# A change to a kernel

A Trainium2 kernel in Tile. Each change is traced through the code before it is run; then its result is given, and at the end why.

## The inputs

From the reference program:

~~~python
D_MODEL = 1024
BATCH = 1
SEQ = 512
DEPTH = 2
EPS = 1e-6
CONV_WIDTH = 3
A_HEADS = 8
A_HEAD_DIM = 64
A_WIDTH = A_HEADS * A_HEAD_DIM
POOL_WINDOWS = (2, 4, 8, 16)
B_GROUPS = len(POOL_WINDOWS)
B_GROUP_DIM = 128
B_WIDTH = B_GROUPS * B_GROUP_DIM
EVEN_IN = 3 * A_WIDTH + B_WIDTH
EVEN_MIX = A_WIDTH + B_WIDTH
CHUNK = 128
C_HEADS = 8
C_HEAD_DIM = 128
C_WIDTH = C_HEADS * C_HEAD_DIM
D_FF = 2816
N_EVEN = (DEPTH + 1) // 2
N_ODD = DEPTH // 2
kernel_name = "hybrid_conv_pool_sgu_trunk"
_drawn_inputs = setup_inputs
def setup_inputs(seed: int = 0) -> dict:
    key = jax.random.key(seed)
    ks = jax.random.split(key, 20)
    f32 = jnp.float32
    nrm = lambda k, shape, s: jax.random.normal(k, shape, f32) * s
    return {
        "x": nrm(ks[0], (BATCH, SEQ, D_MODEL), 1.0),
        "norm_mix": 1.0 + nrm(ks[1], (DEPTH, D_MODEL), 0.05),
        "norm_ffn": 1.0 + nrm(ks[2], (DEPTH, D_MODEL), 0.05),
        "final_norm": 1.0 + nrm(ks[3], (D_MODEL,), 0.05),
        "w_in_even": nrm(ks[4], (N_EVEN, D_MODEL, EVEN_IN), D_MODEL ** -0.5),
        "conv_a": nrm(ks[5], (N_EVEN, CONV_WIDTH, A_WIDTH), CONV_WIDTH ** -0.5),
        "w_pool": nrm(ks[6], (N_EVEN, B_GROUPS, B_GROUP_DIM, B_GROUP_DIM), B_GROUP_DIM ** -0.5),
        "pool_scale": 1.0 + nrm(ks[7], (N_EVEN, B_WIDTH), 0.1),
        "w_out_even": nrm(ks[8], (N_EVEN, EVEN_MIX, D_MODEL), EVEN_MIX ** -0.5),
        "w_in_odd": nrm(ks[9], (N_ODD, D_MODEL, 2 * C_WIDTH), D_MODEL ** -0.5),
        "sgu_norm": 1.0 + nrm(ks[10], (N_ODD, C_WIDTH), 0.05),
        "w_spatial": nrm(ks[11], (N_ODD, C_HEADS, CHUNK, CHUNK), CHUNK ** -0.5),
        "b_spatial": 1.0 + nrm(ks[12], (N_ODD, C_HEADS, CHUNK), 0.05),
        "w_out_odd": nrm(ks[13], (N_ODD, C_WIDTH, D_MODEL), C_WIDTH ** -0.5),
        "w_ffn_gate": nrm(ks[14], (DEPTH, D_MODEL, D_FF), D_MODEL ** -0.5),
        "w_ffn_up": nrm(ks[15], (DEPTH, D_MODEL, D_FF), D_MODEL ** -0.5),
        "conv_ffn": nrm(ks[16], (DEPTH, CONV_WIDTH, D_FF), CONV_WIDTH ** -0.5),
        "b_conv_ffn": nrm(ks[17], (DEPTH, D_FF), 0.02),
        "w_ffn_down": nrm(ks[18], (DEPTH, D_FF, D_MODEL), D_FF ** -0.5),
    }
def setup_inputs(seed=0):
    import zlib
    import numpy as np
    out = dict(_drawn_inputs(seed))
    spreads = {}
    factors = {'sgu_norm': 4.152, 'b_spatial': 2.868, 'b_conv_ffn': 5.152}
    for name, (base, spread) in spreads.items():
        noise = np.random.default_rng([zlib.crc32(name.encode()), seed]).standard_normal(out[name].shape)
        drawn = base * np.exp(spread * noise) if base else spread * noise
        out[name] = __import__('jax').numpy.asarray(drawn.astype(out[name].dtype))
    for name, factor in factors.items():
        out[name] = (out[name] * factor).astype(out[name].dtype)
    return out
~~~

## The kernel

This version passes the check below. Parts that the changes do not touch are left out, as marked.

~~~python
from contextlib import ExitStack
import concourse.bass as bass
import concourse.tile as tile
from concourse import mybir
from concourse._compat import with_exitstack
from concourse.masks import make_identity
F32 = mybir.dt.float32
F32R = mybir.dt.float32r
BF16 = mybir.dt.bfloat16
AF = mybir.ActivationFunctionType
ALU = mybir.AluOpType
PSUM = bass.MemoryType.PSUM
P = 128
D = 1024
S = 512
NK = D // P
NT = S // P
FF = 2816
NF = FF // P
EPS = 1e-6
WINDOWS = (2, 4, 8, 16)
PAD = 16
WARM = 8
LINE = 64
@with_exitstack
def tile_trunk(ctx: ExitStack, tc: tile.TileContext, x, norm_mix, norm_ffn, final_norm,
# ... lines 27 to 32 left out
    cp = ctx.enter_context(tc.tile_pool(name="cp", bufs=1))
    wp = ctx.enter_context(tc.tile_pool(name="wp", bufs=1))
    tp = ctx.enter_context(tc.tile_pool(name="tp", bufs=2))
    ps_mm = ctx.enter_context(tc.tile_pool(name="ps_mm", bufs=7, space=PSUM))
    ps_aux = ctx.enter_context(tc.tile_pool(name="ps_aux", bufs=1, space=PSUM))
    def mm_bank(name):
        return ps_mm.tile([P, 512], F32, tag="mm", name=name)
    def aux_bank(name):
        return ps_aux.tile([P, 512], F32, tag="aux", name=name)
    idle = tp.tile([P, 512], BF16, tag="rstd", name="idle")
    nc.vector.memset(idle, 0.0)
    clock = aux_bank("clock")
    for i in range(WARM):
        nc.tensor.matmul(clock, idle[:, :P], idle, start=i == 0, stop=i == WARM - 1)
    ident = cp.tile([P, P], F32, name="ident")
    make_identity(nc, ident)
    small = cp.tile([P, LINE], F32, name="small")
    ones = small[:, :1]
    nc.gpsimd.memset(ones, 1.0)
    ones_r = cp.tile([P, P], F32R, name="ones_r")
    nc.gpsimd.tensor_copy(ones_r, ones.to_broadcast([P, P]))
    def params0():
        return params("0", [
            ("ca", conv_rows(conv_a[0]), 12), ("psc", rows_of(pool_scale[0]), 4),
            ("ffn", rows_of(norm_ffn[0]), NK), ("cf", conv_rows(conv_ffn[0]), 3 * NF),
            ("bf", rows_of(b_conv_ffn[0]), NF)])
    def params1():
        return params("1", [
            ("mix", rows_of(norm_mix[1]), NK), ("bsp", b_spatial[0], NK),
            ("ffn", rows_of(norm_ffn[1]), NK), ("cf", conv_rows(conv_ffn[1]), 3 * NF),
            ("bf", rows_of(b_conv_ffn[1]), NF)])
    inorder = tc.keep_in_program_order
    eps = small[:, 1:2]
    nc.gpsimd.memset(eps, EPS)
    inv_pos = small[:, PAD : 2 * PAD]
    for t in range(PAD):
        nc.gpsimd.memset(inv_pos[:, t : t + 1], 1.0 / (t + 1))
    def params(layer, rows_, queue=nc.sync):
        rows = sum(n for _, _, n in rows_)
        pk = cp.tile([P, P], F32, tag="pk", bufs=1, name=f"pk{layer}")
        at, views = 0, {}
        for key, ap, n in rows_:
            queue.dma_start(pk[at : at + n, :], ap)
            views[key] = at
            at += n
        ps = aux_bank(f"prm_ps{layer}")
        nc.tensor.transpose(ps[:, :rows], pk[:rows, :], ident[:rows, :rows])
        sb = cp.tile([P, P], F32, tag=f"prm{layer}", name=f"prm{layer}")
        nc.vector.tensor_copy(sb[:, :rows], ps[:, :rows])
        def col(key, i):
            return sb[:, views[key] + i : views[key] + i + 1]
        return col
    def rows_of(ap):
        return ap.rearrange("(r p) -> r p", p=P)
    def conv_rows(ap):
        return ap.rearrange("w (r p) -> (w r) p", p=P)
    def fetch(src, a, b, name):
        raw = wp.tile([P, a, b], F32, tag="raw", bufs=4, name=f"raw_{name}")
        nc.sync.dma_start(raw, src)
        return raw, a, b, name
    def weights(src, a, b, name):
        return parts(*fetch(src, a, b, name))
    def summed(raw, a, b, name):
        hi = wp.tile([P, a, b], F32R, tag="whi", bufs=5, name=f"whi_{name}")
        lo = wp.tile([P, a, b], F32R, tag="wlo", bufs=5, name=f"wlo_{name}")
        nc.scalar.activation(lo, raw, AF.Copy, scale=-1.0)
        nc.gpsimd.dma_start(lo, raw, accum_op=ALU.add)
        nc.scalar.activation(hi, raw, AF.Copy)
        return hi, lo
    def parts(raw, a, b, name):
        hi = wp.tile([P, a, b], F32R, tag="whi", bufs=5, name=f"whi_{name}")
        lo = wp.tile([P, a, b], F32R, tag="wlo", bufs=5, name=f"wlo_{name}")
        nc.scalar.activation(hi, raw, AF.Copy)
        nc.vector.tensor_tensor(lo, raw, hi.bitcast(F32), ALU.subtract)
        return hi, lo
    def mm3(ps, lhs, rhs, start, stop):
        nc.tensor.matmul(ps, lhs[0], rhs[0], start=start, stop=False)
        nc.tensor.matmul(ps, lhs[0], rhs[1], start=False, stop=False)
        nc.tensor.matmul(ps, lhs[1], rhs[0], start=False, stop=stop)
    def group(name, outs, ks, lhs, rhs, tail, on_done, before=None, at_end=None):
        banks = {}
        head = len(ks) - tail
        order = [(i, j) for i in range(head) for j in outs]
        order += [(i, j) for j in outs for i in range(head, len(ks))]
        at = -1
        for i, j in order:
            if i > at and before is not None:
                before(ks[i])
            at = max(at, i)
            if j not in banks:
                banks[j] = mm_bank(f"{name}_{j}")
            mm3(banks[j], lhs(ks[i], j), rhs(ks[i], j), i == 0, i == len(ks) - 1)
            if i == len(ks) - 1 and at_end is None:
                on_done(j, banks[j])
        if at_end is not None:
            at_end()
            for j in outs:
                on_done(j, banks[j])
    h = [cp.tile([P, S], F32, tag=f"h{k}", name=f"h{k}") for k in range(NK)]
    hg = [(cp.tile([P, S], F32R, name=f"hgh{k}"), cp.tile([P, S], F32R, name=f"hgl{k}"))
          for k in range(NK)]
    def hg_k(k):
        return hg[k][0], hg[k][1]
    class Norm:
        def __init__(self, name, gain, apart=False):
            self.name, self.gain, self.n, self.apart = name, gain, 0, apart
            self.ssq = tp.tile([P, S], F32, tag="ssq", bufs=1, name=f"ssq_{name}")
        def add(self, k):
            g = self.gain(k)
            nc.scalar.activation(hg[k][0], h[k], AF.Copy, scale=g)
            nc.vector.scalar_tensor_tensor(hg[k][1], h[k], g, hg[k][0].bitcast(F32),
                                           op0=ALU.mult, op1=ALU.subtract)
            self.square(k)
        def square(self, k, order=lambda ins: ins):
            if self.n == 0:
                order(nc.scalar.activation(self.ssq, h[k], AF.Square))
            elif self.n == NK - 1 and self.apart:
                self.last = tp.tile([P, S], F32, tag="last", bufs=1, name=f"last_{self.name}")
                order(nc.scalar.activation(self.last, h[k], AF.Square))
            else:
                sq = tp.tile([P, S], F32, tag="sq", name=f"sq_{self.name}{k}")
                order(nc.scalar.activation(sq, h[k], AF.Square))
                nc.gpsimd.tensor_tensor(self.ssq, self.ssq, sq, ALU.add)
            self.n += 1
        def rstd(self):
            ps = aux_bank(f"ss_{self.name}")
            hi = tp.tile([P, S], F32R, tag="sq", name=f"ssh_{self.name}")
            lo = tp.tile([P, S], F32R, tag="sq", name=f"ssl_{self.name}")
            nc.scalar.activation(hi, self.ssq, AF.Copy)
            nc.vector.tensor_tensor(lo, self.ssq, hi.bitcast(F32), ALU.subtract)
            nc.tensor.matmul(ps, ones_r, hi, start=True, stop=False)
            nc.tensor.matmul(ps, ones_r, lo, start=False, stop=True)
            r = tp.tile([P, S], F32, tag="rstd", name=f"rstd_{self.name}")
            inv_sqrt(r, ps, S, self.name)
            return r
        def rstd_tokens(self):
            ps = aux_bank(f"sst_{self.name}")
            for t in range(NT):
                ts_ = slice(t * P, (t + 1) * P)
                nc.tensor.matmul(ps[:, t : t + 1], self.ssq[:, ts_], ones, start=True, stop=False)
                nc.tensor.matmul(ps[:, t : t + 1], self.last[:, ts_], ones, start=False, stop=True)
            self.cols = inv_sqrt_cols(ps[:, :NT], NT, f"{self.name}t")
        def rstd_spread(self):
            ps = aux_bank(f"ssr_{self.name}")
            for t in range(NT):
                nc.tensor.transpose(ps[:, t * P : (t + 1) * P],
                                    self.cols[:, t : t + 1].to_broadcast([P, P]), ident)
            r = tp.tile([P, S], F32, tag="rstd", name=f"rstd_{self.name}")
            nc.scalar.copy(r, ps)
            return r
        def rstd_cols(self):
            ps = aux_bank(f"ssc_{self.name}")
            for t in range(NT):
                nc.tensor.matmul(ps[:, t : t + 1], self.ssq[:, t * P : (t + 1) * P],
                                 ones, start=True, stop=True)
            return inv_sqrt_cols(ps[:, :NT], NT, f"{self.name}c")
    def work(key, n, name):
        if n == S:
            return tp.tile([P, S], F32, tag="sq", name=f"{key}_{name}")
        return tp.tile([P, LINE], F32, tag=key, bufs=1, name=f"{key}_{name}")[:, :n]
    def newton(ms, n, name, r):
        sd = work("sd", n, name)
        nc.scalar.activation(sd, ms, AF.Sqrt)
        nc.vector.reciprocal(r, sd)
        nc.vector.tensor_tensor(ms, ms, r, ALU.mult)
        nc.vector.scalar_tensor_tensor(ms, ms, -0.5, r, op0=ALU.mult, op1=ALU.mult)
    def inv_sqrt(r, ss, n, name):
        ms = work("ms", n, name)
        nc.vector.tensor_scalar(ms, ss, 1.0 / D, EPS, op0=ALU.mult, op1=ALU.add)
        newton(ms, n, name, r)
        nc.vector.scalar_tensor_tensor(r, ms, 1.5, r, op0=ALU.add, op1=ALU.mult)
    def inv_sqrt_cols(ss, n, name):
        r = tp.tile([P, LINE], F32, tag="rc", name=f"rc_{name}")[:, :n]
        inv_sqrt(r, ss, n, name)
        return r
    def split(pool, src, name, scale=1.0, tag="a", bufs=None):
        hi = pool.tile([P, S], F32R, tag=f"{tag}hi", bufs=bufs, name=f"{name}_hi")
        lo = pool.tile([P, S], F32R, tag=f"{tag}lo", bufs=bufs, name=f"{name}_lo")
        nc.scalar.activation(hi, src, AF.Copy, scale=scale)
        if isinstance(scale, float):
            nc.vector.tensor_tensor(lo, src, hi.bitcast(F32), ALU.subtract)
        else:
            nc.vector.scalar_tensor_tensor(lo, src, scale, hi.bitcast(F32),
                                           op0=ALU.mult, op1=ALU.subtract)
        return hi, lo
    def conv3(dst, src, w0, w1, w2):
        nc.vector.tensor_scalar_mul(dst, src[:, 0:S], w0)
        nc.vector.scalar_tensor_tensor(dst, src[:, 1 : S + 1], w1, dst, op0=ALU.mult, op1=ALU.add)
        nc.vector.scalar_tensor_tensor(dst, src[:, 2 : S + 2], w2, dst, op0=ALU.mult, op1=ALU.add)
    NPADDED = 3
    ROW = S + PAD
    rows3 = cp.tile([P, NPADDED * ROW + PAD], F32, name="rows3")
    padded = [rows3[:, i * ROW : i * ROW + S + 2] for i in range(NPADDED)]
    for t in padded:
        nc.gpsimd.memset(t[:, 0:2], 0.0)
    turn = [0]
    def padded_tile():
        turn[0] += 1
        return padded[turn[0] % NPADDED]
    def project(name, w, acts, ks, norm, before=None):
        for gi in range(2):
            c0 = gi * 512
            chunks = {}
            for i in range(0, len(ks), 2):
                k0 = min(ks[i], ks[i + 1])
                hi, lo = weights(
                    w[k0 * P : (k0 + 2) * P, c0 : c0 + 512].rearrange("(k p) c -> p k c", p=P),
                    2, 512, f"{name}_{gi}_{k0}")
                chunks[k0], chunks[k0 + 1] = (hi, lo, 0), (hi, lo, 1)
            def lhs(k, j):
                hi, lo, n = chunks[k]
                cs = slice(j * P, (j + 1) * P)
                return hi[:, n, cs], lo[:, n, cs]
            def done(j, ps):
                k = gi * 4 + j
                nc.vector.tensor_tensor(h[k], ps, h[k], ALU.add)
                if norm is not None:
                    norm.add(k)
            group(f"{name}{gi}", range(4), ks, lhs, lambda k, j: acts[k], 4, done,
                  before if gi == 0 else None)
    prm0 = prm1 = None
    def in_fetch(name, w, c0, k, n):
        return fetch(w[k * P : (k + n) * P, c0 : c0 + 512].rearrange("(k p) c -> p k c", p=P),
                     n, 512, f"{name}_{k}")
    def in_parts(chunks, k, raw):
        hi, lo = parts(*raw)
        for i in range(raw[1]):
            chunks[k + i] = hi[:, i, :], lo[:, i, :]
    def in_group(name, w, c0, lhs_is_weight, on_done, tail, chunks=None, before=None):
        if chunks is None:
            chunks = {}
            for k in range(0, NK, 2):
                in_parts(chunks, k, in_fetch(name, w, c0, k, 2))
        def wt(k, j):
            cs = slice(j * P, (j + 1) * P)
            return chunks[k][0][:, cs], chunks[k][1][:, cs]
        def wt_wide(k, j):
            return chunks[k]
        def tokens(k, j):
            cs = slice(j * P, (j + 1) * P)
            return hg[k][0][:, cs], hg[k][1][:, cs]
        if lhs_is_weight:
            group(name, range(4), list(range(NK)), wt, lambda k, j: hg_k(k), tail, on_done, before)
        else:
            group(name, range(4), list(range(NK)), tokens, wt_wide, tail, on_done, before)
    def mixer0():
        nonlocal prm0
        w = w_in_even[0]
        with tc.tile_pool(name="m0", bufs=1) as mp:
            prm_mix = params("mix", [("mix", rows_of(norm_mix[0]), NK)], nc.scalar)
            norm = Norm("m0", lambda k: prm_mix("mix", k))
            zchunks = {}
            xt = {}
            def load(k, n):
                t = mp.tile([P, NT, n * P], F32, tag="four", bufs=5, name=f"xt{k}")
                nc.sync.dma_start(
                    t, x[:, k * P : (k + n) * P].rearrange("(t p) d -> p t d", p=P))
                for i in range(n):
                    xt[k + i] = t[:, :, i * P : (i + 1) * P]
                raws[k] = in_fetch("z", w, 1536, k, n)
            raws = {}
            for k, n in ((0, 1), (1, 1), (2, 2), (4, 2)):
                load(k, n)
            def turn(k):
                ps = mm_bank(f"xt_ps{k}")
                for t in range(NT):
                    nc.tensor.transpose(ps[:, t * P : (t + 1) * P], xt[k][:, t, :], ident)
                if k in raws:
                    raw, a, b, name = raws.pop(k)
                    hi = wp.tile([P, a, b], F32R, tag="whi", bufs=5, name=f"whi_{name}")
                    lo = wp.tile([P, a, b], F32R, tag="wlo", bufs=5, name=f"wlo_{name}")
                    for i in range(a):
                        zchunks[k + i] = hi[:, i, :], lo[:, i, :], raw[:, i, :]
                whi, wlo, wraw = zchunks[k]
                inorder(nc.scalar.activation(whi, wraw, AF.Copy))
                inorder(nc.vector.tensor_copy(h[k], ps))
                g = prm_mix("mix", k)
                inorder(nc.scalar.activation(hg[k][0], h[k], AF.Copy, scale=g))
                inorder(nc.vector.tensor_tensor(wlo, wraw, whi.bitcast(F32), ALU.subtract))
                inorder(nc.vector.scalar_tensor_tensor(
                    hg[k][1], h[k], g, hg[k][0].bitcast(F32), op0=ALU.mult, op1=ALU.subtract))
                norm.square(k, inorder)
                if k == 0:
                    load(6, 2)
            def ahead(k):
                for i in (0, 1) if k == 0 else (k + 1,):
                    if i < NK:
                        turn(i)
            W = S + PAD
            mix = {}
            pooled = {}
            rstd = [None]
            def z_done(g, ps):
                if rstd[0] is None:
                    rstd[0] = norm.rstd()
                win = WINDOWS[g]
                z = mp.tile([P, S + LINE], F32, tag="z", bufs=2, name=f"z{g}")[:, :W]
                nc.gpsimd.memset(z[:, :PAD], 0.0)
                nc.scalar.copy(z[:, PAD:], ps)
                nc.vector.tensor_tensor(z[:, PAD:], z[:, PAD:], rstd[0], ALU.mult)
                s, step = z, 1
                while step < win:
                    s2 = mp.tile([P, S + LINE], F32, tag="zs", bufs=3, name=f"zs{g}_{step}")[:, :W]
                    lo_c = 2 * step - 1
                    nc.vector.tensor_tensor(s2[:, lo_c:], s[:, lo_c:], s[:, lo_c - step : W - step],
                                            ALU.add)
                    s, step = s2, 2 * step
                pl = mp.tile([P, S], F32, tag="pl", bufs=2, name=f"pl{g}")
                nc.vector.scalar_tensor_tensor(pl, s[:, PAD:], 1.0 / win, z[:, PAD:],
                                               op0=ALU.mult, op1=ALU.subtract)
                e = win - 1
                nc.vector.tensor_tensor(pl[:, :e], s[:, PAD : PAD + e], inv_pos[:, :e], ALU.mult)
                nc.vector.tensor_tensor(pl[:, :e], pl[:, :e], z[:, PAD : PAD + e], ALU.subtract)
                pooled[g] = split(mp, pl, f"pl{g}", tag="mix", bufs=8)
            in_group("z", w, 1536, True, z_done, 2, zchunks, ahead)
            prm0 = params0()
            wpl = mp.tile([P, 4, P], F32, name="wpl")
            nc.sync.dma_start(wpl, w_pool[0].rearrange("g c d -> c g d"))
            wpl_hi = mp.tile([P, 4, P], F32R, name="wpl_hi")
            wpl_lo = mp.tile([P, 4, P], F32R, name="wpl_lo")
            nc.scalar.activation(wpl_hi, wpl, AF.Copy)
            nc.vector.tensor_tensor(wpl_lo, wpl, wpl_hi.bitcast(F32), ALU.subtract)
            ac = {}
            def c_done(j, ps):
                if j % 2 == 0:
                    ac["pair"] = mp.tile([P, 2, S], F32, tag="four", bufs=5, name=f"ac{j}")
                t = ac["pair"][:, j % 2, :]
                nc.vector.tensor_tensor(t, ps, rstd[0], ALU.mult)
                nc.gpsimd.tensor_tensor(t, t, rstd[0], ALU.mult)
                ac[j] = t
            in_group("ac", w, 512, True, c_done, 4)
            cv = {}
            def v_done(j, ps):
                p = padded_tile()
                nc.vector.tensor_tensor(p[:, 2:], ps, ac[j], ALU.mult)
                if j % 2 == 0:
                    cv["pair"] = mp.tile([P, 2, S], F32, tag="four", bufs=5, name=f"cv{j}")
                t = cv["pair"][:, j % 2, :]
                conv3(t, p, *(prm0("ca", 4 * i + j) for i in range(3)))
                nc.gpsimd.tensor_tensor(t, t, rstd[0], ALU.mult)
                cv[j] = t
            in_group("av", w, 1024, True, v_done, 4)
            for g in range(4):
                ps = mm_bank(f"pm{g}")
                mm3(ps, (wpl_hi[:, g, :], wpl_lo[:, g, :]), pooled[g], True, True)
                mix[4 + g] = split(mp, ps, f"yb{g}", scale=prm0("psc", g), tag="mix", bufs=8)
            def b_done(j, ps):
                nc.vector.tensor_tensor(cv[j], ps, cv[j], ALU.mult)
                mix[j] = split(mp, cv[j], f"ya{j}", tag="mix", bufs=8)
            in_group("ab", w, 0, True, b_done, 4)
            nxt = Norm("f0", lambda k: prm0("ffn", k), apart=True)
            project("oe", w_out_even[0], mix, [4, 5, 6, 7, 0, 1, 2, 3], nxt)
            return nxt
    PARTS = ((0, 6), (6, 12), (12, 18), (18, 22))
    HALF = S // 2
    NP = NK // 2
    PAIRS = [k for i in range(NP) for k in (i, i + NP)]
    def ffn_weights(layer, f, order):
        cs = slice(f * P, (f + 2) * P)
        return {(key, half): fetch(
            (w_ffn_gate if key == "g" else w_ffn_up)[layer][half * 512 : (half + 1) * 512, cs]
            .rearrange("(k p) c -> p k c", p=P), 4, 256, f"{key}{layer}_{f}_{half}")
            for key, half in order}
    class Ffn:
        def __init__(self, layer, prm, norm, ap, sums):
            self.layer, self.prm, self.ap, self.acts = layer, prm, ap, {}
            self.norm, self.sums = norm, sums
            self.t23, self.t41 = {}, {}
        def conv(self, t, ft):
            ap, prm, n = self.ap, self.prm, f"{self.layer}_{ft}"
            c = ap.tile([P, S], F32, tag="c", bufs=2, name=f"c{n}")
            nc.scalar.activation(c, t[:, 0:S], AF.Copy, scale=prm("cf", ft))
            for i in (1, 2):
                nc.vector.scalar_tensor_tensor(c, t[:, i : S + i], prm("cf", i * NF + ft), c,
                                               op0=ALU.mult, op1=ALU.add)
            return c
        def silu(self, c, ft):
            s = self.ap.tile([P, S], F32, tag="s", bufs=3, name=f"s{self.layer}_{ft}")
            nc.scalar.activation(s, c, AF.Silu, bias=self.prm("bf", ft))
            return s
        def act(self, ft, s):
            self.acts[ft] = split(self.ap, s, f"a{self.layer}_{ft}", tag="a", bufs=6)
        def pair_weights(self, f, order, by_dma=""):
            ch = {}
            for key, half in order:
                name = f"{key}{self.layer}_{f}_{half}"
                raw = wp.tile([P, 4, 2 * P], F32, tag="raw", bufs=4, name=f"raw_{name}")
                w = (w_ffn_gate if key == "g" else w_ffn_up)[self.layer][:, f * P : (f + 2) * P]
                w = w.rearrange("(h k p) c -> p h k c", h=2, p=P)
                for h_ in range(2):
                    nc.sync.dma_start(raw.rearrange("p (k h) c -> p h k c", h=2)[:, h_],
                                      w[:, h_, 2 * half : 2 * half + 2])
                ch[key, half] = (summed if key in by_dma else parts)(raw, 4, 2 * P, name)
            return ch
        def direct(self, f, normed, sets, ch, before=lambda i, j: None):
            layer = self.layer
            banks = {}
            for js in sets:
                for i, k in enumerate(PAIRS):
                    for j in js:
# ... lines 433 to 435 left out
                        if j not in banks:
                            banks[j] = mm_bank(f"gu{layer}_{f}_{j}")
                        mm3(banks[j], (hi[:, i % 4, c], lo[:, i % 4, c]), hg_k(k),
                            i == 0, i == NK - 1)
            def evacuate():
                r = self.r
                gates = []
                for j in range(2):
                    t = padded_tile()
                    if normed:
                        nc.scalar.copy(t[:, 2:], banks[j])
                    else:
                        nc.vector.tensor_tensor(t[:, 2:], banks[j], r, ALU.mult)
                    s = self.silu(self.conv(t, f + j), f + j)
                    if not normed:
                        nc.gpsimd.tensor_tensor(s, s, r, ALU.mult)
                    gates.append(s)
                for j, s in enumerate(gates):
# ... lines 454 to 456 left out
        def normalize(self, kp):
            n, r = f"{self.layer}_{kp}", self.r
            x = self.ap.tile([P, 2, S], F32, tag="sum", bufs=3, name=f"x{n}")
            for i, k in enumerate((kp, kp + NP)):
                nc.vector.scalar_tensor_tensor(x[:, i, :], h[k], self.prm("ffn", k), r,
                                               op0=ALU.mult, op1=ALU.mult)
            def halves(dst, src):
                nc.scalar.activation(dst[0], src, AF.Copy)
                nc.vector.tensor_tensor(dst[1], src, dst[0].bitcast(F32), ALU.subtract)
            halves(hg[kp], x[:, 0, :])
            halves(hg[kp + NP], x[:, 1, :])
            b11, b12 = x[:, 0, :HALF], x[:, 0, HALF:]
            b21, b22 = x[:, 1, :HALF], x[:, 1, HALF:]
            t = self.ap.tile([P, 4, HALF], F32, tag="sum", bufs=3, name=f"t{n}")
            nc.vector.tensor_tensor(t[:, 1, :], b22, b12, ALU.subtract)
            nc.vector.tensor_tensor(t[:, 0, :], t[:, 1, :], b11, ALU.add)
            nc.vector.tensor_tensor(t[:, 3, :], b12, b11, ALU.subtract)
            nc.vector.tensor_tensor(t[:, 2, :], b21, t[:, 0, :], ALU.subtract)
            self.t23[kp] = self.sums(kp)
            t41 = self.ap.tile([P, 2, 2, HALF], F32R, name=f"t41_{n}")
            self.t41[kp] = t41[:, 0], t41[:, 1]
            for (hi, lo), src in ((self.t23[kp], t[:, :2, :]), (self.t41[kp], t[:, 2:, :])):
                if kp < 2:
                    halves((hi, lo), src)
                    continue
                nc.scalar.activation(lo, src, AF.Copy, scale=-1.0)
                nc.gpsimd.dma_start(lo, src, accum_op=ALU.add)
                nc.scalar.activation(hi, src, AF.Copy)
        def moving(self, product, kp):
            if product in (1, 2, 3):
                k = kp if product == 1 else kp + NP
                c = slice(HALF, S) if product == 3 else slice(0, HALF)
                return hg[k][0][:, c], hg[k][1][:, c]
            if product in (6, 7):
                return tuple(t[:, product - 6, :] for t in self.t23[kp])
            return tuple(t[:, {4: 0, 5: 1}[product], :] for t in self.t41[kp])
        def seven(self, f):
            layer, ap, n = self.layer, self.ap, f"{self.layer}_{f}"
            raws = ffn_weights(layer, f, [(key, half) for key in "ug" for half in range(2)])
            r0, r1 = raws["u", 0][0], raws["u", 1][0]
            stat = {}
            def pair(name):
                return [wp.tile([P, 2, 4, P], F32R, tag=f"w{x}", bufs=5, name=f"w{x}_{name}_{n}")
                        for x in ("hi", "lo")]
            def halves(hi, lo, src):
                nc.scalar.activation(hi, src, AF.Copy)
                nc.vector.tensor_tensor(lo, src, hi.bitcast(F32), ALU.subtract)
            def put(product, hi_lo, i):
                stat[product] = hi_lo[0][:, i], hi_lo[1][:, i]
            w = pair("a11")
            halves(w[0][:, 0], w[1][:, 0], r0[:, :, :P])
            put(1, w, 0)
            gate = [parts(*raws["g", 0])]
            s23 = ap.tile([P, 2, 4, P], F32, tag="sum", bufs=3, name=f"s23_{n}")
            s14 = ap.tile([P, 2, 4, P], F32, tag="sum", bufs=3, name=f"s14_{n}")
            nc.vector.tensor_tensor(s14[:, 0], r0[:, :, P:], r1[:, :, P:], ALU.add)
            nc.vector.tensor_tensor(s23[:, 0], s14[:, 0], r0[:, :, :P], ALU.subtract)
            nc.vector.tensor_tensor(s23[:, 1], r0[:, :, :P], r0[:, :, P:], ALU.subtract)
            w = pair("s23")
            halves(*w, s23)
            put(6, w, 0)
            put(7, w, 1)
            gate.append(parts(*raws["g", 1]))
            nc.vector.tensor_tensor(s14[:, 1], r1[:, :, :P], s23[:, 0], ALU.subtract)
            w = pair("s14")
            halves(*w, s14)
# ... lines 523 to 528 left out
            BANK = {1: "a", 6: "a", 7: "a", 4: "a", 5: "e", 3: "e", 2: "b"}
            banks, opened = {}, set()
            def multiply(product):
# ... lines 532 to 536 left out
                for kp in range(NP):
                    b_hi, b_lo = self.moving(product, kp)
                    a_hi, a_lo = hi[:, kp, :], lo[:, kp, :]
                    for l, r, end in ((a_hi, b_hi, False), (a_hi, b_lo, False),
                                      (a_lo, b_hi, kp == NP - 1)):
                        nc.tensor.matmul(ps, l, r, start=at not in opened, stop=end,
                                         skip_group_check=True)
                        opened.add(at)
                return ps
            def gates(half):
                for k in PAIRS[half * 4 : half * 4 + 4]:
                    for j in range(2):
                        if j not in banks:
                            banks[j] = mm_bank(f"g{j}{n}")
                        hi, lo = gate[k // 4]
                        c = slice(j * P, (j + 1) * P)
                        mm3(banks[j], (hi[:, k % 4, c], lo[:, k % 4, c]), hg_k(k),
                            k == PAIRS[0], k == PAIRS[-1])
            kept = ap.tile([P, 3, HALF], F32, tag="kept", bufs=1, name=f"kept{n}")
            def keep(i, ps):
                nc.scalar.copy(kept[:, i, :], ps)
            def add(i, ps):
                nc.vector.tensor_tensor(kept[:, i, :], ps, kept[:, i, :], ALU.add)
# ... lines 560 to 582 left out
            self.act(f, s[0])
        def hidden(self, f, before=lambda i, j: None):
            if f == 0:
                def first(i, j):
                    before(i, j)
                    if (i, j) == (1, 0):
                        self.norm.rstd_tokens()
                    elif (i, j) == (2, 2):
                        self.r = self.norm.rstd_spread()
# ... lines 592 to 601 left out
    def ffn0(norm):
        nonlocal prm1
        with tc.tile_pool(name="f0", bufs=1) as ap:
            def sums(kp):
                return [ap.tile([P, 2, HALF], F32R, name=f"t23{i}_{kp}") for i in "hl"]
# ... lines 607 to 616 left out
    def mixer1(norm):
        w = w_in_odd[0]
        with tc.tile_pool(name="m1", bufs=1) as mp:
            g_bc = mp.tile([P, 1, D], F32, name="g_bc")
            nc.scalar.dma_start(g_bc, sgu_norm.rearrange("(o l) d -> o l d", o=1)
                                .to_broadcast([P, 1, D]))
            ws = mp.tile([P, NK, P], F32, tag="v", bufs=4, name="ws")
# ... lines 624 to 626 left out
            wsT_hi = mp.tile([P, NK, P], F32R, name="wsT_hi")
            wsT_lo = mp.tile([P, NK, P], F32R, name="wsT_lo")
# ... lines 629 to 638 left out
            def r_of(t):
                if not rcol:
                    rcol.append(norm.rstd_cols())
                return rcol[0][:, t : t + 1]
            v = [mp.tile([P, D], F32, tag="v", bufs=4, name=f"v{t}") for t in range(NT)]
            ssv = mp.tile([P, 4, PAD], F32, name="ssv")[:, :, :NT]
            def v_done(half):
                def done(t, ps):
                    dst = v[t][:, half * 512 : (half + 1) * 512]
                    nc.scalar.activation(dst, ps, AF.Gelu, scale=r_of(t))
                    sq = tp.tile([P, S], F32, tag="sq", name=f"sqv{half}_{t}")
                    nc.scalar.activation(sq, dst, AF.Square, accum_out=ssv[:, half, t : t + 1])
                return done
# ... lines 652 to 656 left out
            for half in range(2):
                hi = mp.tile([P, NT, S], F32R, tag="vn", bufs=4, name=f"vnh{half}")
                lo = mp.tile([P, NT, S], F32R, tag="vn", bufs=4, name=f"vnl{half}")
# ... lines 660 to 667 left out
            def u_done(half):
                u[half] = mp.tile([P, NT, S], F32, tag="u", bufs=2, name=f"u{half}")
                def done(t, ps):
                    nc.scalar.activation(u[half][:, t, :], ps, AF.Gelu, scale=r_of(t))
                return done
            def by_chunk(ap):
                return ap.rearrange("p (n c) -> p n c", c=P)
            def spatial(j):
                ps = mm_bank(f"sp{j}")
                cs = slice(j % 4 * P, (j % 4 + 1) * P)
                mm3(ps, (wsT_hi[:, j, :], wsT_lo[:, j, :]),
                    (vn[j // 4][0][:, :, cs], vn[j // 4][1][:, :, cs]), True, True)
                if j % 2 == 0:
                    gt["pair"] = mp.tile([P, 2, S], F32, tag="v", bufs=4, name=f"gt{j}")
                g = by_chunk(gt["pair"][:, j % 2, :])
                nc.vector.tensor_tensor(
                    g, by_chunk(ps),
                    g_bc[:, :, j * P : (j + 1) * P].to_broadcast([P, NT, P]), ALU.mult)
                gt[j] = g
            def gated(j):
                nc.vector.scalar_tensor_tensor(
                    gt[j], gt[j], prm1("bsp", j), u[j // 4][:, :, j % 4 * P : (j % 4 + 1) * P],
                    op0=ALU.add, op1=ALU.mult)
            def turned(j):
                half, i = j // 4, j % 4
                if i == 0:
                    mix["t", half] = [mp.tile([P, 4, S], F32R, tag="vn", bufs=4,
                                              name=f"mx{half}_{n}") for n in range(2)]
                ps = mm_bank(f"mT{j}")
                for t in range(NT):
                    nc.tensor.transpose(ps[:, t * P : (t + 1) * P], gt[j][:, t, :], ident)
                hi, lo = (x[:, i, :] for x in mix["t", half])
                nc.scalar.activation(hi, ps, AF.Copy)
                nc.vector.tensor_tensor(lo, ps, hi.bitcast(F32), ALU.subtract)
                mix[j] = hi, lo
# ... lines 703 to 707 left out
            def first_half(k):
                if 2 <= k < 6:
                    turned(k - 2)
# ... lines 711 to 713 left out
            def second_half(k):
                if 1 <= k < 4:
                    for j in ((4,), (5,), (6, 7))[k - 1]:
                        turned(j)
# ... lines 718 to 720 left out
    def ffn1(norm):
        with tc.tile_pool(name="f1", bufs=1) as ap:
            def sums(kp):
                return [cp.tile([P, 2, HALF], F32R, tag=f"h{k}", name=f"t23_{k}")
                        for k in (kp, kp + NP)]
            ffn = Ffn(1, prm1, norm, ap, sums)
            acts = ffn.acts
            y = [ap.tile([P, D], F32, name=f"y{t}") for t in range(NT)]
            ssf = ap.tile([P, NT, PAD], F32, name="ssf")[:, :, :2]
            def turn_residual(t, half):
                ps = mm_bank(f"hT{t}_{half}")
                for i in range(4):
                    nc.tensor.transpose(ps[:, i * P : (i + 1) * P],
                                        h[half * 4 + i][:, t * P : (t + 1) * P], ident)
                nc.scalar.copy(y[t][:, half * 512 : (half + 1) * 512], ps)
            def before(i, j):
                if i < 2:
                    turn_residual(j, i)
            for a, b in PARTS:
                for f in range(a, b, 2):
                    ffn.hidden(f, before=before)
                last = b == NF
                if last:
                    fin = wp.tile([P, D], F32, tag="raw", bufs=4, name="fin")
                    nc.scalar.dma_start(
                        fin, final_norm.rearrange("(o d) -> o d", o=1).to_broadcast([P, D]))
                    root = small[:, 2:3]
                    nc.scalar.activation(root, eps, AF.Sqrt)
                ch = {}
                for ft in range(a, b):
                    ch[ft] = weights(w_ffn_down[1][ft * P : (ft + 1) * P, :]
                                     .rearrange("(k p) c -> p k c", p=P), 1, D, f"dn1_{ft}")
                def lhs(ft, j):
                    ts_ = slice((j // 2) * P, (j // 2 + 1) * P)
                    return acts[ft][0][:, ts_], acts[ft][1][:, ts_]
                def rhs(ft, j):
                    c = slice((j % 2) * 512, (j % 2 + 1) * 512)
                    return ch[ft][0][:, 0, c], ch[ft][1][:, 0, c]
                yf = {}
                def done(j, ps):
                    t, half = j // 2, j % 2
                    dst = y[t][:, half * 512 : (half + 1) * 512]
                    nc.vector.tensor_tensor(dst, ps, dst, ALU.add)
                    if not last:
                        return
                    sq = tp.tile([P, S], F32, tag="sq", name=f"sqf{j}")
                    ss = ssf[:, t, half : half + 1]
                    nc.scalar.activation(sq, dst, AF.Square, accum_out=ss)
                    yf[half] = ap.tile([P, S], F32, tag="s", bufs=3, name=f"yf{j}")
                    nc.vector.tensor_tensor(yf[half], dst, fin[:, half * 512 : (half + 1) * 512],
# ... lines 771 to 776 left out
                    r = tp.tile([P, LINE], F32, tag="rc", name=f"rc_fin{t}")[:, :1]
                    newton(ms, 1, f"fin{t}", r)
                    nc.vector.tensor_scalar(ms, ms, 1.5, None, op0=ALU.add)
                    for c in range(2):
                        cs = slice(c * 512, (c + 1) * 512)
                        nc.vector.tensor_scalar(y[t][:, cs], yf[c], r, ms,
                                                op0=ALU.mult, op1=ALU.mult)
                        nc.sync.dma_start(out[t * P : (t + 1) * P, cs], y[t][:, cs])
                group8(f"dn{a}", list(range(a, b)), lhs, rhs, 4, done)
    def group8(name, ks, lhs, rhs, tail, on_done):
        banks = {}
        head = len(ks) - tail
        order = [(i, j) for i in range(head) for j in range(8)]
        order += [(i, j) for j in range(8) for i in range(head, len(ks))]
        for i, j in order:
            if j not in banks:
                banks[j] = mm_bank(f"{name}_{j}") if j < 7 else aux_bank(f"{name}_{j}")
            mm3(banks[j], lhs(ks[i], j), rhs(ks[i], j), i == 0, i == len(ks) - 1)
            if i == len(ks) - 1:
                on_done(j, banks[j])
    n = mixer0()
# ... lines 798 to 800 left out
_INS = ["x", "norm_mix", "norm_ffn", "final_norm", "w_in_even", "conv_a", "w_pool", "pool_scale",
        "w_out_even", "w_in_odd", "sgu_norm", "w_spatial", "b_spatial", "w_out_odd", "w_ffn_gate",
        "w_ffn_up", "conv_ffn", "b_conv_ffn", "w_ffn_down"]
_OUTS = [((1, 512, 1024), "float32")]
def kernel(**inputs):
# ... lines 806 to 809 left out
    from concourse.bass_utils import run_bass_kernel_spmd as _run
    nc = _bacc.Bacc("TRN2", target_bir_lowering=False, num_devices=1)
    arrays, args = {}, []
    for name in _INS:
        a = _np.ascontiguousarray(inputs[name])
        arrays[f"in_{name}_dram"] = a
        args.append(nc.dram_tensor(f"in_{name}_dram", a.shape, _mybir.dt.from_np(a.dtype),
                                   kind="ExternalInput").ap())
    for i, (shape, dtype) in enumerate(_OUTS):
        dt = _mybir.dt.from_np(_np.dtype(dtype))
        args.append(nc.dram_tensor(f"out_{i}_dram", shape, dt, kind="ExternalOutput").ap())
# ... lines 821 to 825 left out
~~~

## The check

Each version is built for the chip and then run in the instruction-level simulator with its race detector on. The run must end, and the outputs must be finite and agree with the reference within bounds. A version can fail by a data race, a semaphore race, a deadlock, NaN or inf, wrong values, a read of memory that it has not written, or a refusal by the build. The simulator fills memory that was never written with NaN and refuses most reads of bytes that still belong to an earlier tile. Tile gives a tile its slot at its first write; tiles of one tag take their slots in the order in which the code first writes them, while other ready work may be reordered; a deadlock over slots is found when the kernel is built.

## Change 1, to the kernel above

~~~diff
--- before.py
+++ after.py
@@ -49,8 +49,6 @@
     small = cp.tile([P, LINE], F32, name="small")
     ones = small[:, :1]
     nc.gpsimd.memset(ones, 1.0)
-    ones_r = cp.tile([P, P], F32R, name="ones_r")
-    nc.gpsimd.tensor_copy(ones_r, ones.to_broadcast([P, P]))
     def params0():
         return params("0", [
             ("ca", conv_rows(conv_a[0]), 12), ("psc", rows_of(pool_scale[0]), 4),
@@ -77,7 +75,7 @@
             at += n
         ps = aux_bank(f"prm_ps{layer}")
         nc.tensor.transpose(ps[:, :rows], pk[:rows, :], ident[:rows, :rows])
-        sb = cp.tile([P, P], F32, tag=f"prm{layer}", name=f"prm{layer}")
+        sb = cp.tile([P, P], F32, tag="prm0" if layer == "0" else "prm1", name=f"prm{layer}")
         nc.vector.tensor_copy(sb[:, :rows], ps[:, :rows])
         def col(key, i):
             return sb[:, views[key] + i : views[key] + i + 1]
@@ -93,15 +91,15 @@
     def weights(src, a, b, name):
         return parts(*fetch(src, a, b, name))
     def summed(raw, a, b, name):
-        hi = wp.tile([P, a, b], F32R, tag="whi", bufs=5, name=f"whi_{name}")
-        lo = wp.tile([P, a, b], F32R, tag="wlo", bufs=5, name=f"wlo_{name}")
+        hi = wp.tile([P, a, b], F32R, tag="whi", bufs=6, name=f"whi_{name}")
+        lo = wp.tile([P, a, b], F32R, tag="wlo", bufs=6, name=f"wlo_{name}")
         nc.scalar.activation(lo, raw, AF.Copy, scale=-1.0)
         nc.gpsimd.dma_start(lo, raw, accum_op=ALU.add)
         nc.scalar.activation(hi, raw, AF.Copy)
         return hi, lo
     def parts(raw, a, b, name):
-        hi = wp.tile([P, a, b], F32R, tag="whi", bufs=5, name=f"whi_{name}")
-        lo = wp.tile([P, a, b], F32R, tag="wlo", bufs=5, name=f"wlo_{name}")
+        hi = wp.tile([P, a, b], F32R, tag="whi", bufs=6, name=f"whi_{name}")
+        lo = wp.tile([P, a, b], F32R, tag="wlo", bufs=6, name=f"wlo_{name}")
         nc.scalar.activation(hi, raw, AF.Copy)
         nc.vector.tensor_tensor(lo, raw, hi.bitcast(F32), ALU.subtract)
         return hi, lo
@@ -111,7 +109,7 @@
         nc.tensor.matmul(ps, lhs[1], rhs[0], start=False, stop=stop)
     def group(name, outs, ks, lhs, rhs, tail, on_done, before=None, at_end=None):
         banks = {}
-        head = len(ks) - tail
+        head = max(0, len(ks) - tail)
         order = [(i, j) for i in range(head) for j in outs]
         order += [(i, j) for j in outs for i in range(head, len(ks))]
         at = -1
@@ -147,24 +145,13 @@
             if self.n == 0:
                 order(nc.scalar.activation(self.ssq, h[k], AF.Square))
             elif self.n == NK - 1 and self.apart:
-                self.last = tp.tile([P, S], F32, tag="last", bufs=1, name=f"last_{self.name}")
+                self.last = tp.tile([P, S], F32, tag="rstd", name=f"last_{self.name}")
                 order(nc.scalar.activation(self.last, h[k], AF.Square))
             else:
                 sq = tp.tile([P, S], F32, tag="sq", name=f"sq_{self.name}{k}")
                 order(nc.scalar.activation(sq, h[k], AF.Square))
                 nc.gpsimd.tensor_tensor(self.ssq, self.ssq, sq, ALU.add)
             self.n += 1
-        def rstd(self):
-            ps = aux_bank(f"ss_{self.name}")
-            hi = tp.tile([P, S], F32R, tag="sq", name=f"ssh_{self.name}")
-            lo = tp.tile([P, S], F32R, tag="sq", name=f"ssl_{self.name}")
-            nc.scalar.activation(hi, self.ssq, AF.Copy)
-            nc.vector.tensor_tensor(lo, self.ssq, hi.bitcast(F32), ALU.subtract)
-            nc.tensor.matmul(ps, ones_r, hi, start=True, stop=False)
-            nc.tensor.matmul(ps, ones_r, lo, start=False, stop=True)
-            r = tp.tile([P, S], F32, tag="rstd", name=f"rstd_{self.name}")
-            inv_sqrt(r, ps, S, self.name)
-            return r
         def rstd_tokens(self):
             ps = aux_bank(f"sst_{self.name}")
             for t in range(NT):
@@ -280,7 +267,7 @@
         w = w_in_even[0]
         with tc.tile_pool(name="m0", bufs=1) as mp:
             prm_mix = params("mix", [("mix", rows_of(norm_mix[0]), NK)], nc.scalar)
-            norm = Norm("m0", lambda k: prm_mix("mix", k))
+            norm = Norm("m0", lambda k: prm_mix("mix", k), apart=True)
             zchunks = {}
             xt = {}
             def load(k, n):
@@ -299,8 +286,8 @@
                     nc.tensor.transpose(ps[:, t * P : (t + 1) * P], xt[k][:, t, :], ident)
                 if k in raws:
                     raw, a, b, name = raws.pop(k)
-                    hi = wp.tile([P, a, b], F32R, tag="whi", bufs=5, name=f"whi_{name}")
-                    lo = wp.tile([P, a, b], F32R, tag="wlo", bufs=5, name=f"wlo_{name}")
+                    hi = wp.tile([P, a, b], F32R, tag="whi", bufs=6, name=f"whi_{name}")
+                    lo = wp.tile([P, a, b], F32R, tag="wlo", bufs=6, name=f"wlo_{name}")
                     for i in range(a):
                         zchunks[k + i] = hi[:, i, :], lo[:, i, :], raw[:, i, :]
                 whi, wlo, wraw = zchunks[k]
@@ -322,13 +309,23 @@
             mix = {}
             pooled = {}
             rstd = [None]
+            zs = {}
+            def z_copy(g, ps):
+                zs[g] = mp.tile([P, S + LINE], F32, tag="z", bufs=2, name=f"z{g}")[:, :W]
+                nc.gpsimd.memset(zs[g][:, :PAD], 0.0)
+                nc.scalar.copy(zs[g][:, PAD:], ps)
             def z_done(g, ps):
-                if rstd[0] is None:
-                    rstd[0] = norm.rstd()
-                win = WINDOWS[g]
-                z = mp.tile([P, S + LINE], F32, tag="z", bufs=2, name=f"z{g}")[:, :W]
-                nc.gpsimd.memset(z[:, :PAD], 0.0)
-                nc.scalar.copy(z[:, PAD:], ps)
+                if g == 0:
+                    norm.rstd_tokens()
+                elif g == 2:
+                    rstd[0] = norm.rstd_spread()
+                    z_pool(0)
+                    z_pool(1)
+                z_copy(g, ps)
+                if g > 1:
+                    z_pool(g)
+            def z_pool(g):
+                win, z = WINDOWS[g], zs[g]
                 nc.vector.tensor_tensor(z[:, PAD:], z[:, PAD:], rstd[0], ALU.mult)
                 s, step = z, 1
                 while step < win:
@@ -383,7 +380,7 @@
             nxt = Norm("f0", lambda k: prm0("ffn", k), apart=True)
             project("oe", w_out_even[0], mix, [4, 5, 6, 7, 0, 1, 2, 3], nxt)
             return nxt
-    PARTS = ((0, 6), (6, 12), (12, 18), (18, 22))
+    PARTS = ((0, 2), (2, 6), (6, 10), (10, 14), (14, 18), (18, 22))
     HALF = S // 2
     NP = NK // 2
     PAIRS = [k for i in range(NP) for k in (i, i + NP)]
@@ -411,7 +408,7 @@
             nc.scalar.activation(s, c, AF.Silu, bias=self.prm("bf", ft))
             return s
         def act(self, ft, s):
-            self.acts[ft] = split(self.ap, s, f"a{self.layer}_{ft}", tag="a", bufs=6)
+            self.acts[ft] = split(self.ap, s, f"a{self.layer}_{ft}", tag="a", bufs=4)
         def pair_weights(self, f, order, by_dma=""):
             ch = {}
             for key, half in order:
@@ -496,7 +493,7 @@
             r0, r1 = raws["u", 0][0], raws["u", 1][0]
             stat = {}
             def pair(name):
-                return [wp.tile([P, 2, 4, P], F32R, tag=f"w{x}", bufs=5, name=f"w{x}_{name}_{n}")
+                return [wp.tile([P, 2, 4, P], F32R, tag=f"w{x}", bufs=6, name=f"w{x}_{name}_{n}")
                         for x in ("hi", "lo")]
             def halves(hi, lo, src):
                 nc.scalar.activation(hi, src, AF.Copy)
@@ -785,7 +782,7 @@
                 group8(f"dn{a}", list(range(a, b)), lhs, rhs, 4, done)
     def group8(name, ks, lhs, rhs, tail, on_done):
         banks = {}
-        head = len(ks) - tail
+        head = max(0, len(ks) - tail)
         order = [(i, j) for i in range(head) for j in range(8)]
         order += [(i, j) for j in range(8) for i in range(head, len(ks))]
         for i, j in order:
~~~

### Trace

1. The hunks, in order.
- `ones_r` and its GpSimd copy are removed from `cp`.
- `params`: `sb` takes tag `prm0` for layer "0", otherwise `prm1`, so `prmmix` and `prm1` share one slot of `cp` (bufs=1).
- `summed`, `parts`, `turn`, `pair`: tags `whi`/`wlo` go from 5 to 6 slots.
- `group`, `group8`: `head` is clamped at 0.
- `Norm.square`: `last` moves from tag `last` to tag `rstd` (`tp`, 2 slots).
- `Norm.rstd` is removed.
- Norm "m0" becomes `apart=True`.
- `z_done` is split into `z_copy` and `z_pool`; tags `z` (2), `zs` (3), `pl` (2), `mix` (8), the `aux` bank.
- `PARTS` becomes 2,4,4,4,4,4 wide.
- `act`: tags `ahi`/`alo` go from 6 to 4 slots.

2. Removed names. In the printed lines `ones_r` is read only inside `rstd`, and `norm.rstd()` is called only in the old `z_done`. Parts of `direct`, `done`, `evacuate`, `ffn0`, `ffn1`, `hidden`, `kernel`, `mixer1`, `multiply` and `seven` are left out and cannot be traced. The removed block carried waits on `ssq`, two `sq` slots and the `aux` bank; `rstd_tokens` reads `ssq` itself and Tile derives its waits anew.

3. Can the `prm1` slot form a cycle? `prmmix` is read by `prm_mix("mix", k)` in `turn(k)`, k = 0..7, all inside group "z". The layer-1 tile is written by `params1()`, not called in `mixer0`; `prm1` is declared `nonlocal` in `ffn0`. Its `tensor_copy` waits for the readers in `turn(7)`, which depend on nothing from `params1`. No cycle is closed here.

4. Is `last` written for "m0" before it is read? Group "z" has 8 ks, tail 2, head 6. `before(6)` at (6,0) runs `turn(7)`, the eighth `norm.square`, with `self.n == 7 == NK - 1`, so `last_m0` is written in full, [128, 512]. `z_done(0)` follows at (7,0). `rstd_tokens` reads `ssq` (k = 0..6) and `last` (k = 7): all eight chunks are summed once.

5. PSUM flags in `rstd_tokens`. For t = 0..3, column t gets `start=True` then `start=False`. The Trainium skill, "PSUM — Partial Sum Buffer", states that a first matmul clears the written-bits of the bank but not the data, and that matmuls start and complete in program order. Each pair closes before the next opens, so column 0 keeps its sum when t = 1 clears the bits. `inv_sqrt_cols(ps[:, :NT], ...)` reads only the four written columns. `rstd_spread` writes columns 0..511 with four transposes of the broadcast `cols[:, t]`, so `r[p, t*128+c]` is the factor of token t*128+c, the layout the old `rstd` gave.

6. Tag `rstd`, two slots. First writes in code order: `idle`, `last_m0`, `rstd_m0`, `last_f0`, `rstd_f0`. `last_m0` takes the second slot. `rstd_m0` needs `idle` or `last_m0` released; the warm matmuls release `idle`. `last_f0` is written in `project("oe")` and needs a free slot: `last_m0` was last read at `z_done(0)`. `rstd_f0` needs `rstd_m0` released (last read in `v_done`) or `last_f0` (read in `rstd_tokens` at (1,0)). In layer 1, `last_f1` and `rstd_f1` find `last_f0` and `rstd_f0` with readers earlier in the code. Never more than two are live in the printed lines.

7. Tag `z`, two slots. g=0: `rstd_tokens`, copy to z0. g=1: copy to z1. g=2: `rstd_spread`, `z_pool(0)`, `z_pool(1)`, then copy to z2, which needs z0 released; its last reader is `pl[:, :e] - z[...]` in `z_pool(0)`, earlier in the code. g=3: z3 needs z1, released by `z_pool(1)`. `rstd[0]` is set before the first `z_pool`. Each z gets columns 0..15 from the memset and 16..527 from the copy, so `z_pool` reads written bytes. On ScalarE the order is copy z1, copy `r`, the splits of pl0 and pl1, copy z2; each waits only on earlier work. Four `pooled` pairs take 4 of 8 `mix` slots, in order 0..3.

8. The `aux` bank: `prm_psmix`, `sst_m0`, `ssr_m0`, `prm_ps0`. `ssr_m0` waits for the `tensor_scalar` that reads `sst_m0`, which its own input `cols` depends on too. One slot suffices. The work tags `ms`, `sd` (1 slot) and `rc` (2) are released after `inv_sqrt` and after the spread.

9. `PARTS` and `head`. First part (0,2): `ffn.hidden(0)`, ks = [0,1], `head = max(0, 2 - 4) = 0`; order (0,0),(1,0),(0,1),...; start at i=0, stop at i=1. Without the clamp `range(-2, 2)` would run; with it each k appears once. Middle part (10,14): f = 10, 12, head 0, four ks. Last part (18,22): `last = b == NF` holds, 22 == 22. The parts cover 0..21 in even pairs. `y` is written by `turn_residual` in `hidden(0)` through `first`, before `done` of part (0,2) reads it.

10. Are four `a` slots enough? A part holds at most four acts, read by that part's group. After a part with four acts, the next part's first `act` needs one of them released, which occurs after the down group's matmuls, earlier in the code. The printed `self.act(f, s[0])` belongs to the pair f; the placing of the other calls is left out. `ch` holds four `whi` tiles of six through `group8`, fewer than the six chunks of the old parts' first use at five slots with head 2.

11. SBUF, per partition, limit about 208 KiB (the Trainium skill, "SBUF — State Buffer"), about 212,800 bytes. Fixed pools before: `cp` 58,560 (ident 512, small 256, ones_r 512, pk 512, three prm 1,536, h 16,384, hg 32,768, rows3 6,400 gives 58,880; the latter figure stands). `wp` 14 × 4,096 = 57,344. `tp` rstd 4,096, ssq 2,048, last 2,048, sq 4,096, ms, sd, rc 1,024 = 13,312. Sum 129,536. After: +8,192 − 512 − 512 − 2,048 = 134,656.
`m0`: four 5 × 4,096 = 20,480; z 2 × 2,304 = 4,608; zs 6,912; pl 4,096; mix 16 × 2,048 = 32,768; wpl 6,144; sum 75,008. Total 209,664, which leaves about 3,200 bytes.
`m1`: g_bc 4,096; v 16,384; wsT 8,192; ssv 256; vn 32,768; u 16,384; sum 78,080. Total 212,736, about 100 bytes under the limit; small tiles in the lines left out cannot be added.
`f0`, `f1`: a shrinks by 2 × 2 × 2,048 = 8,192, more than the 5,120 gained.

12. Weighing. No printed line gives a race, an unwritten read, a cycle or a changed value. The tightest points are the `m1` space total, about 100 bytes under an approximate limit, which would show as a refusal by the build, and slot counts in lines left out. The riskiest new access is the write of z2 into the slot of z0. The forecast is that the version passes, with lack of space as the most likely alternative.

Verdict before the run: it passes the check (chance of passing: 70 in 100).

### Result

The version passed the check. It also gave the right result on a Trainium2 chip.

## Why change 1 passed

A near version read memory that it had not written, or went out of bounds:

~~~text
RuntimeError: Attempt to read data for psum tensor d0_00_0_1532 (id: 48) accessed memory that's potentially conflicting with
  - oe1_1_1114 (line 39, id: 39)
~~~

From that version to this one:

~~~diff
--- before.py
+++ after.py
@@ -110,5 +110,5 @@
     def group(name, outs, ks, lhs, rhs, tail, on_done, before=None, at_end=None):
         banks = {}
-        head = len(ks) - tail
+        head = max(0, len(ks) - tail)
         order = [(i, j) for i in range(head) for j in outs]
         order += [(i, j) for j in outs for i in range(head, len(ks))]
@@ -783,5 +783,5 @@
     def group8(name, ks, lhs, rhs, tail, on_done):
         banks = {}
-        head = len(ks) - tail
+        head = max(0, len(ks) - tail)
         order = [(i, j) for i in range(head) for j in range(8)]
         order += [(i, j) for j in range(8) for i in range(head, len(ks))]
~~~

The fragile place is the new first part `(0, 2)` of `PARTS`, which is shorter than the tail of 4. `head = max(0, len(ks) - tail)` gives 0, so i runs 0, 1 and `i == 0` puts `start=True` on the first matmul into each bank. The old parts were 6, 6, 6 and 4 wide, so `head` was never negative.

Without the clamp `head` is -2 and i runs -2, -1, 0, 1. The first `mm3` into a new bank has `start=False`. The Trainium skill, "PSUM — Partial Sum Buffer", states the deciding rule: a matmul without the first flag adds onto the bank's contents where the written-bit is set. The simulator refused that read, since the bytes of `d0_00_0` still belonged to `oe1_1`, a bank of `project("oe", ...)`.

The name `d0_00_0` fits `f"{name}{gi}"` and `f"{name}_{j}"`, so the reader is likely the first down projection of `ffn0`, through `project` and `group`; that call is left out. `group8` has the same fault for `ffn1`, which no message shows.

At i = 0 `start=True` would overwrite the stale sums, so the near version might give right values on a chip; not run.

The trace in hindsight. Step 9 decided it: `head = max(0, 2 - 4) = 0`, "start at i=0". It followed only `ffn1` and `group8`, and saw the clamp as preventing repeated k, not a first matmul with `start=False`. Step 12 ranked z2 as the riskiest access; the near run points to the clamp.

Step 11's "`cp` 58,560" is false; the sum is 58,880, as corrected there. Its other totals recount.

Steps 3, 6, 9 (the writing of `y`) and 10 rested partly on left-out lines. The pass settles the `m1` space doubt (212,736 of about 212,800 bytes) and the slot counts.

To carry over. When a change shortens the list of contraction steps given to a loop that sets `start` by `i == 0`, run the index range by hand for the shortest list. Check in every caller that the first matmul into each new PSUM bank carries `start=True`.
